# A change to a kernel

A Trainium2 kernel in Tile. Each change is traced through the code before it is run; then its result is given, and at the end why.

## The inputs

From the reference program:

~~~python
D_MODEL = 1024
BATCH = 1
SEQ = 512
DEPTH = 1
D_RNN = D_MODEL // 2
RNN_BLOCKS = 8
RNN_BLOCK = D_RNN // RNN_BLOCKS
CONV_WIDTH = 4
LRU_C = 8.0
N_HEADS = 8
HEAD_DIM = 64
N_KV = 2
REP = N_HEADS // N_KV
D_ATT = N_HEADS * HEAD_DIM
CMP_LEN = 32
CMP_STRIDE = 16
CMP_HIDDEN = 256
SLC_BLOCK = 64
SLC_TOPK = 16
WINDOW = 512
Q_BLOCK = 64
D_FF = 4 * D_MODEL
EPS = 1e-6
NEG = -1e30
FORCED = 1e4
kernel_name = 'hybrid_rglru_nsa_block'
_drawn_inputs = setup_inputs
def setup_inputs(seed: int = 0) -> dict:
    key = jax.random.key(seed)
    ks = jax.random.split(key, 32)
    L = DEPTH
    f32 = jnp.float32
    def nrm(k, shape, scale):
        return jax.random.normal(k, shape, f32) * scale
    def gain(k, n):
        return 1.0 + 0.05 * jax.random.normal(k, (L, n), f32)
    d_in = 2 * D_RNN + D_ATT + 6 * N_KV * HEAD_DIM + 3 * N_HEADS
    u = jax.random.uniform(ks[31], (L, D_RNN), f32, minval=0.9, maxval=0.999)
    a0 = u ** (1.0 / LRU_C)
    lam = jnp.log(a0) - jnp.log1p(-a0)
    return {
        'x': nrm(ks[0], (BATCH, SEQ, D_MODEL), 1.0),
        'c': nrm(ks[1], (BATCH, D_MODEL), 1.0),
        'ada_w': nrm(ks[2], (L, D_MODEL, 6 * D_MODEL), 0.1 * D_MODEL ** -0.5),
        'ada_b': nrm(ks[3], (L, 6 * D_MODEL), 0.01),
        'pre_norm_mix': gain(ks[4], D_MODEL),
        'w_in': nrm(ks[5], (L, D_MODEL, d_in), D_MODEL ** -0.5),
        'conv_w': nrm(ks[6], (L, CONV_WIDTH, D_RNN), CONV_WIDTH ** -0.5),
        'conv_b': nrm(ks[7], (L, D_RNN), 0.01),
        'lru_wa': nrm(ks[8], (L, RNN_BLOCKS, RNN_BLOCK, RNN_BLOCK), RNN_BLOCK ** -0.5),
        'lru_ba': nrm(ks[9], (L, D_RNN), 0.01),
        'lru_wx': nrm(ks[10], (L, RNN_BLOCKS, RNN_BLOCK, RNN_BLOCK), RNN_BLOCK ** -0.5),
        'lru_bx': nrm(ks[11], (L, D_RNN), 0.01),
        'lru_lambda': lam,
        'cmp_pos_k': nrm(ks[12], (L, CMP_LEN, HEAD_DIM), 0.1),
        'cmp_w1_k': nrm(ks[13], (L, CMP_LEN * HEAD_DIM, CMP_HIDDEN), (CMP_LEN * HEAD_DIM) ** -0.5),
        'cmp_w2_k': nrm(ks[14], (L, CMP_HIDDEN, HEAD_DIM), CMP_HIDDEN ** -0.5),
        'cmp_pos_v': nrm(ks[15], (L, CMP_LEN, HEAD_DIM), 0.1),
        'cmp_w1_v': nrm(ks[16], (L, CMP_LEN * HEAD_DIM, CMP_HIDDEN), (CMP_LEN * HEAD_DIM) ** -0.5),
        'cmp_w2_v': nrm(ks[17], (L, CMP_HIDDEN, HEAD_DIM), CMP_HIDDEN ** -0.5),
        'norm_rnn_out': gain(ks[18], D_RNN),
        'norm_att_out': gain(ks[19], D_ATT),
        'w_out': nrm(ks[20], (L, D_RNN + D_ATT, D_MODEL), (D_RNN + D_ATT) ** -0.5),
        'post_norm_mix': gain(ks[21], D_MODEL),
        'pre_norm_mlp': gain(ks[22], D_MODEL),
        'w_ff1': nrm(ks[23], (L, D_MODEL, D_FF), D_MODEL ** -0.5),
        'w_ff2': nrm(ks[24], (L, D_FF, D_MODEL), D_FF ** -0.5),
        'post_norm_mlp': gain(ks[25], D_MODEL),
    }
def setup_inputs(seed=0):
    import zlib
    import numpy as np
    out = dict(_drawn_inputs(seed))
    spreads = {}
    factors = {'lru_ba': 47.487, 'lru_bx': 31.379, 'cmp_pos_k': 8.0}
    for name, (base, spread) in spreads.items():
        noise = np.random.default_rng([zlib.crc32(name.encode()), seed]).standard_normal(out[name].shape)
        drawn = base * np.exp(spread * noise) if base else spread * noise
        out[name] = __import__('jax').numpy.asarray(drawn.astype(out[name].dtype))
    for name, factor in factors.items():
        out[name] = (out[name] * factor).astype(out[name].dtype)
    return out
~~~

## The kernel

This version passes the check below. Parts that the changes do not touch are left out, as marked.

~~~python
from contextlib import ExitStack
import concourse.bass as bass
import concourse.tile as tile
from concourse import mybir
F32 = mybir.dt.float32
F32R = mybir.dt.float32r
I32 = mybir.dt.int32
AF = mybir.ActivationFunctionType
ALU = mybir.AluOpType
PSUM = bass.MemoryType.PSUM
P = 128
S = 512
D = 1024
NT = 4
KD = 8
DFF = 4096
NF = DFF // P
NEG = -1e30
BIG = 3e38
# ... lines 20 to 26 stand in the diff
PART_BUFS = 4
SYNC = 0.17
TABLES = {AF.Exp: ("exp",), AF.Tanh: ("exp", "sigmoid", "gelu"), AF.Sigmoid: ("sigmoid",), AF.Sqrt: ("sqrt",),
          AF.Gelu_apprx_tanh: ("gelu",)}
DMA_LAT = 2.0
class Clocks:
# ... lines 33 to 39 left out
    def tile(self, pool, tag, bufs, shape, dtype, name):
        t = pool.tile(shape, dtype, tag=tag, bufs=bufs, name=name)
        key = t.tensor.name
        ring = self.slots.setdefault((id(pool), tag), [])
        if len(ring) < bufs:
            self.base[key] = 0.0
        else:
            old = ring.pop(0)
            self.base[key] = self.last(old)
            self.boxes.pop(old, None)
        ring.append(key)
        return t
# ... lines 52 to 69 left out
    def ready(self, *aps):
        r = 0.0
        for ap in aps:
            p0, p1, lo, hi = self.box(ap)
            for b in self.boxes.get(ap.tensor.name, ()):
                if b[0] < p1 and p0 < b[1] and b[2] < hi and lo < b[3]:
                    r = max(r, b[4])
        return r
    def issue(self, eng, cost, outs, ins):
# ... lines 79 to 95 left out
        done = end + (DMA_LAT if eng == "dma" else 0.0)
# ... lines 97 to 108 left out
    def mm(self, out, lhs, rhs, start, stop):
        n = out.free_size()
        fast = 1 if rhs.dtype == F32R and n >= 256 else 4
        self.issue("pe", n * fast / 2400 + 0.002, [out], [lhs, rhs])
        self.nc.tensor.matmul(out, lhs, rhs, start=start, stop=stop)
    def turn(self, out, src, ident):
        self.issue("pe", out.free_size() / 1175, [out], [src])
        self.nc.tensor.transpose(out, src, ident)
    def act(self, out, src, func, scale=1.0, bias=0.0, accum_out=None):
        ins = [src] + [a for a in (scale, bias) if not isinstance(a, float)]
        outs = [out] + ([accum_out] if accum_out is not None else [])
        cost = 0.05 + out.free_size() / 1200 + 0.043 * (src.space != PSUM) + 0.05 * (len(ins) + len(outs) - 2)
        if func in TABLES and self.table not in TABLES[func]:
            self.table = TABLES[func][0]
            self.free["act"] += 1.3
        self.issue("act", cost, outs, ins)
        kw = {} if accum_out is None else {"accum_out": accum_out}
        self.nc.scalar.activation(out, src, func, scale=scale, bias=bias, **kw)
# ... lines 127 to 144 left out
    def dve(self, what, out, *args, **kw):
        self.elem("dve", what, out, *args, **kw)
    def pool(self, what, out, *args, **kw):
        self.elem("pool", what, out, *args, **kw)
    def load(self, out, src):
        self.free["dge"] = max(self.free["dge"], 0.0) + 0.47
        self.free["dma"] = max(self.free["dma"], self.free["dge"])
        self.issue("dma", out.free_size() * out.shape[0] * 4 / 360000.0, [out], [src])
        self.nc.sync.dma_start(out, src)
class Stream:
    def __init__(self, gen):
        self.gen, self.want, self.done = gen, None, False
        self.advance()
    def ready(self):
        return float("inf") if self.done else self.want()
    def advance(self):
        try:
# ... lines 162 to 168 stand in the diff
        r = [s.ready() for s in lead]
        k = next((i for i, v in enumerate(r) if v <= now + 0.02), None)
        if k is None:
            k = min(range(len(r)), key=lambda i: r[i]) if r else None
# ... lines 173 to 183 stand in the diff
                    break
                s.advance()
class Weights:
    def __init__(self, clk, pool):
        self.clk, self.pool, self.jobs, self.index = clk, pool, [], {}
        self.loaded, self.parts, self.raw_live, self.part_live = {}, {}, [], []
        self.l = self.s = 0
        self.done = False
    def add(self, name, n, loads, split=True):
        self.index[name] = len(self.jobs)
        self.jobs.append((name, n, loads, split))
# ... lines 195 to 200 left out
    def ready(self):
        a = self.action()
        if a == "load":
            return 0.0
        if a is None:
            return float("inf")
        name, n, _, split = self.jobs[self.s]
        if not split:
            return 0.0
        c = self.clk
        return max(c.ready(self.loaded[name][:, :n]), c.slot(self.pool, "hi", PART_BUFS),
                   c.slot(self.pool, "lo", PART_BUFS), min(c.free["act"], c.free["dve"]))
    def load(self):
        name, _, loads, _ = self.jobs[self.l]
        raw = self.clk.tile(self.pool, "raw", RAW_BUFS, [P, 1024], F32, f"raw_{name}")
        for view, src in loads:
            self.clk.load(view(raw), src)
        self.loaded[name] = raw
        self.raw_live.append(name)
        self.l += 1
    def split(self):
        name, n, _, split = self.jobs[self.s]
        raw = self.loaded[name]
# ... lines 224 to 234 left out
    def advance(self):
        getattr(self, self.action())()
# ... lines 237 to 249 left out
def split_f32(c, hi, lo, src):
    n = hi.free_size()
    sb = src.space != PSUM
    if c.free["act"] + n / 1200 + 0.05 <= c.free["dve"] + n / (1900 if sb else 930) or not sb:
        c.act(hi, src, AF.Copy)
    else:
        c.dve("tensor_copy", hi, src)
    if sb and max(c.free["pool"], c.ready(hi)) + n / 450 < max(c.free["dve"], c.ready(hi)) + n / 930 + 0.1:
        c.pool("tensor_sub", lo, src, hi.bitcast(F32))
    else:
        c.dve("tensor_sub", lo, src, hi.bitcast(F32))
# ... lines 261 to 267 stand in the diff
    ctx = ExitStack()
    x, out = x[0], out[0]
    ada_w, w_in, w_out, w_ff1, w_ff2 = ada_w[0], w_in[0], w_out[0], w_ff1[0], w_ff2[0]
    count = [0]
    def nm(s):
        count[0] += 1
        return f"{s}_{count[0]}"
    const = ctx.enter_context(tc.tile_pool(name="const", bufs=1))
    wts = ctx.enter_context(tc.tile_pool(name="wts", bufs=1))
# ... lines 277 to 279 left out
    mp = mp_ctx.enter_context(tc.tile_pool(name="mp", bufs=1))
# ... lines 281 to 286 left out
    events = set()
    INF = float("inf")
    def bank(tag):
        return clk.tile(psum, tag, banks[tag], [P, 512], F32, nm(tag))
    def bank_free(tag):
        return clk.slot(psum, tag, banks[tag])
    def small(pl, tag, bufs, shape, dtype=F32):
# ... lines 294 to 299 stand in the diff
        v = t.rearrange("p a b -> p (a b)")[:, :2048].rearrange("p (a b) -> p a b", a=2)
        return [v[:, 0, :], v[:, 1, :]]
# ... lines 302 to 308 stand in the diff
        else:
            dve("tensor_copy", out, src)
    def tok(t):
        return slice(t * P, (t + 1) * P)
    def half(n):
        return slice(n * 512, n * 512 + 512)
# ... lines 315 to 321 stand in the diff
    load(vec1[V_PM:V_PM + 8, :], rows(pre_norm_mix))
    load(vec1[V_AB:V_AB + 48, :], rows(ada_b))
    xt = []
    for h in range(2):
        xt += halves(r8())
    ident = const.tile([P, P], F32, name="ident")
# ... lines 328 to 331 left out
    ones = const.tile([P, P], F32, name="ones")
# ... lines 333 to 349 left out
    cols = const.tile([P, 64], F32, name="cols")
    dve("tensor_copy", cols, pv1[:, :64])
    sil = const.tile([P, 8], F32, name="sil")
    cc = cols[:, V_C:V_C + 8]
    act(sil, cc, AF.Exp, scale=-1.0)
# ... lines 355 to 357 left out
    ab1 = const.tile([P, 48], F32, name="ab1")
# ... lines 359 to 370 left out
    V = [mp.tile([P, 4, 64], F32, name=f"V{t}") for t in range(NT)]
    VC = [mp.tile([32, 64], F32, name=f"VC{g}") for g in range(2)]
    attT = mp.tile([P, 4, 512], F32, name="attT")
    eg1 = [mp.tile([P, 3, 2, 4], F32, name=f"eg{t}") for t in range(NT)]
    hh = [hp.tile([P, 512], F32R, name=f"hh{k}") for k in range(KD)]
    hl = [hp.tile([P, 512], F32R, name=f"hl{k}") for k in range(KD)]
    W = Weights(clk, wts)
# ... lines 378 to 400 stand in the diff
        for n in range(2):
            for k2 in range(2):
                r0 = hf_ * 512 + k2 * 256
                W.add(f"o{hf_}{n}{k2}", 1024, [(lambda r: r.rearrange("p (k c) -> p k c", k=2),
                                               w_out[r0:r0 + 256, half(n)].rearrange("(k p) c -> p k c", p=P))])
    for f in range(NF):
        column_job(f"f{f}", w_ff1, f * P)
    for f in range(NF):
        W.add(f"d{f}", 1024, [(lambda r: r, w_ff2[tok(f), :])])
    def norm_x(t):
        ss = scol()
        act(ar_tile(), xt[t], AF.Square, accum_out=ss)
        rstd_of(ss, D)
        dve("tensor_scalar", xt[t], xt[t], ss, None, op0=ALU.mult)
    def ada_load(j, kh):
        w = p_tile()[:, :1024]
        wv = w.rearrange("p (k s q) -> p k s q", k=4, s=2)
        for s in range(2):
            src = ada_w[kh * 512:(kh + 1) * 512, s * D + j * P:s * D + (j + 1) * P]
            load(wv[:, :, s, :], src.rearrange("(k p) q -> p k q", p=P))
# ... lines 421 to 427 stand in the diff
                dve("tensor_scalar", acc, src, sil[:, 0:1], None, op0=ALU.mult)
            else:
                dve("scalar_tensor_tensor", acc, src, sil[:, k:k + 1], acc, op0=ALU.mult, op1=ALU.add)
        return acc
    accs = {}
    def prep_h(j, at):
        acc = accs.pop(j)
        pt = bank("tp")
        for t in range(NT):
            turn(pt[:, tok(t)], xt[t][:, tok(j)], ident)
        ps = bank("tp")
# ... lines 439 to 444 left out
        hf = pt_tile(F32)
        act(hh[j], pt, AF.Identity, bias=sa[:, 0:1], scale=sa[:, 1:2])
        act(hf, pt, AF.Identity, bias=sa[:, 0:1], scale=sa[:, 1:2])
# ... lines 448 to 452 left out
    wave = [bank("f"), bank("f"), bank("s"), bank("s"), bank("s"), bank("pv")]
    def first_wave():
        at = {0: [ada_load(0, 0)]}
# ... lines 456 to 459 left out
        at[1] = [ada_load(1, kh) for kh in range(2)]
# ... lines 461 to 469 left out
        at[2] = [ada_load(2, kh) for kh in range(2)]
        accs[1] = ada_chain(at[1], None, 0)
        prep_h(0, at)
        for j in range(KD):
# ... lines 474 to 478 left out
            if not last:
                if j + 2 < KD:
                    W.load()
                if j + 3 < KD:
                    at[j + 3] = [ada_load(j + 3, kh) for kh in range(2)]
                W.split()
                prep_h(j + 1, at)
                for n in range(6):
                    mm(wave[n], wgt[1][:, sl[n]], hh[j], False, False)
# ... lines 488 to 494 stand in the diff
            if j == 1:
                load(vec2[V_CB:V_CB + 4, :], rows(conv_b))
                load(vec2[V_BA:V_BA + 4, :], rows(lru_ba))
# ... lines 498 to 503 stand in the diff
            if j >= 5:
                while W.action() == "load" and W.l < KD + 3:
                    W.load()
                if j < 7:
                    W.split()
# ... lines 509 to 514 left out
    def q_evac(n, ps):
        for e in range(2):
            h = 2 * n + e
            act(Q[h][0:64, :], ps[64 * e:64 * e + 64, :], AF.Copy, scale=2.0 ** (h + 1) / 8.0)
        for e in range(2):
            h = 2 * n + e
            dve("scalar_tensor_tensor", Q[h][64:128, :], ps[64 * e:64 * e + 64, :], 2.0 ** (h + 1) / 8.0,
                Q[h][0:64, :].bitcast(F32), op0=ALU.mult, op1=ALU.subtract)
    def k_evac(ps, which):
        later = []
        for g in range(2):
# ... lines 526 to 530 left out
            k2 = K2[g][:, c0:c0 + 512].rearrange("p (a b) -> p a b", b=P)
# ... lines 532 to 534 left out
        for k2, src, k1 in later:
            for rs in (slice(0, 64), slice(64, 128)):
                dve("tensor_sub", k2[rs], src, k1[rs].bitcast(F32))
    kk = r8().rearrange("p a b -> p (a b)")[:, :2048].rearrange("p (v g t) -> p v g t", v=2, g=2)
    def kk_evac(v, on_dve):
        for g in range(2):
            for par in range(2):
                dst = kk[64 * par:64 * par + 64, v, g, 0:512 - par]
                src = wave[2 + v][64 * g:64 * g + 64, par:512]
                if on_dve:
# ... lines 545 to 551 stand in the diff
    cmt = mp.tile([P, 768], F32, name="cmt")
# ... lines 553 to 564 stand in the diff
                    src = kk[:, v, g, 16 * lh:16 * lh + 496].rearrange("p (c l two) -> p l c two", l=8,
                                                                      two=2)[:, :, :, 0]
                    p0 = V_PK + 16 * v + 8 * lh
                    pb = col2[:, p0:p0 + 8].unsqueeze(2).to_broadcast([P, 8, 31])
                    dve("tensor_add", blk[:, v, 8 * lh:8 * lh + 8, 32 * g:32 * g + 31], src, pb)
        events.add("blk")
# ... lines 571 to 579 stand in the diff
            yield lambda: max(W.when(name), clk.ready(hh[k], hl[k]), bank_free("f") if k == 0 else 0.0)
            if k == 0:
                w, ps = W.get(name), bank("f")
            mm3(ps, (w[0][:, tok(k)], w[1][:, tok(k)]), (hh[k], hl[k]), k == 0, k == KD - 1)
        W.drop(name)
# ... lines 585 to 591 stand in the diff
                    ps = bank(tag)[:, :280]
                wb = W.get(f"v{k // 3}")
                sl = slice((k % 3) * 280, (k % 3) * 280 + 280)
                mm(ps, hh[k][:, tok(t)], wb[0][:, sl], k == 0, False)
                mm(ps, hh[k][:, tok(t)], wb[1][:, sl], False, False)
                mm(ps, hl[k][:, tok(t)], wb[0][:, sl], False, k == KD - 1)
                if t == NT - 1 and k in (2, 5, 7):
                    W.drop(f"v{k // 3}")
            src = ps[:, :256].rearrange("p (a b) -> p a b", b=64)
            act(V[t], src, AF.Copy)
            e = eg1[t].rearrange("p b g r -> p (b g r)")
            act(e, ps[:, 256:280], AF.Exp, scale=-1.0)
            dve("tensor_scalar", e, e, 1.0, None, op0=ALU.add)
    def compress(v):
        for l4 in range(4):
            yield after("blk", lambda: max(W.when(f"c{v}{l4}"), bank_free("f") if l4 == 0 else 0.0))
            if l4 == 0:
                ph = bank("f")
            rv = W.get(f"c{v}{l4}").rearrange("p (l j) -> p l j", l=4)
            for l in range(4):
                ll = 4 * l4 + l
                mm(ph[:64, :256], blk[:, v, ll, :], rv[:, l, :], ll == 0, ll == 15)
            W.drop(f"c{v}{l4}")
# ... lines 615 to 617 left out
    def compress_out(hids):
# ... lines 619 to 632 left out
        pc2 = bank("tp")
        for g in range(2):
            for a in range(2):
                mm(pc2[:32, 64 * g:64 * g + 64], hidT[:, 1, a, 32 * g:32 * g + 32], w2t[:, 1, a, 0:64], a == 0, a == 1)
        for g in range(2):
            act(VC[g], pc2[:32, 64 * g:64 * g + 64], AF.Copy)
        events.add("vc")
# ... lines 640 to 684 stand in the diff
        yt = halves(r8()) + halves(r8())
        late["y"] = yt
        for n in range(2):
            for t in range(NT):
                for k in range(4):
                    nmw = f"o0{n}{k // 2}"
                    yield lambda: max(W.when(nmw), clk.ready(late["rh"][k], late["rl"][k]),
# ... lines 692 to 703 left out
        for t in range(NT):
            for n in range(2):
                for k in range(4):
# ... lines 707 to 712 left out
                    wk = [w[z][:, half(k % 2)] for z in range(2)]
                    mm3(ps, (Q[k][:, tok(t)], Q[4 + k][:, tok(t)]), wk, k == 0, k == 3)
                    if t == NT - 1 and k % 2:
                        W.drop(nmw)
                dve("scalar_tensor_tensor", yt[t][:, half(n)], ps, late["ra"][t], yt[t][:, half(n)],
                    op0=ALU.mult, op1=ALU.add)
            events.add(f"y{t}")
# ... lines 720 to 759 stand in the diff
            for e in range(2):
                load(wbt[64 * e:64 * e + 64, m, :, 64 * e:64 * e + 64],
                     w[0].rearrange("(c two) i j -> two i c j", two=2)[e])
        yield after("blk")
        lam = col2[:, V_LAM:V_LAM + 4]
        nl, e_, s_, s2, po, res = (sp[:, k, :] for k in range(6))
        dve("tensor_scalar", nl, lam, -1.0, None, op0=ALU.mult)
# ... lines 767 to 784 left out
        for ct in range(4):
            yield after(f"x{ct}", lambda: clk.ready(rnn["xpad"][:, ct, 3:515]))
            xpad = rnn["xpad"]
            if ct == 0:
                xc = rnn["xc"] = r8()
# ... lines 790 to 792 left out
            for j in range(3):
                yield lambda: 0.0
                k = V_CW + 4 * j + ct
                dve("scalar_tensor_tensor", o, xpad[:, ct, j:j + 512], col2[:, k:k + 1], o,
                    op0=ALU.mult, op1=ALU.add)
        events.add("xc")
        yield after("ri")
# ... lines 800 to 813 stand in the diff
            dve("scalar_tensor_tensor", o, rt[:, ct, :512], 1.0, tt[:, ct, :512], op0=ALU.add, op1=ALU.mult)
            yield lambda: 0.0
            dve("tensor_scalar", o, o, -1.0, 1.0, op0=ALU.mult, op1=ALU.add)
        yield lambda: clk.free["act"]
        for ct in range(4):
            act(tt[:, ct, :512], tt[:, ct, :512], AF.Sqrt)
        for ct in range(4):
# ... lines 821 to 823 left out
            pool("tensor_mul", o, o, it[:, ct, :512])
        for ct in range(4):
            yield lambda: clk.ready(tt[:, ct, :512])
            dve("tensor_tensor_scan", it[:, ct, :512], at[ct], tt[:, ct, :512], 0.0, op0=ALU.mult, op1=ALU.add)
        yield after("g", lambda: clk.free["act"])
        gt = rnn["g"]
        for ct in range(4):
# ... lines 831 to 846 stand in the diff
            for ct in range(4):
                mm(ps[:, t:t + 1], sq[ct][:, tok(t)], ones[:, 0:1], ct == 0, ct == 3)
        r = scol(4)
        dve("tensor_copy", r, ps[:, 0:4])
# ... lines 851 to 876 stand in the diff
            return [(384, 288)]
        if i == 1:
            return [(256, 288), (K_W, 256)]
# ... lines 880 to 885 left out
    def att_scores():
        for u, (g, i, pair) in enumerate(units):
            base = 128 * (3 - i)
            segs = ((K_C, K_W), (base, K_C), (K_W, K_W + P * (i + 1)))
            tiles = []
            for e in range(2):
                h = 4 * g + 2 * pair + e
                slope = 2.0 ** -(h + 1)
                ch = seg_chunks(i)
                def can():
                    if u >= 2 and f"u{u - 2}" not in events or "vc" not in events or "wave" not in events:
                        return INF
                    if g == 0 and f"q{pair}" not in events:
                        return INF
                    return max(clk.ready(Q[h], K1[g], K2[g]), clk.slot(psum, "s", 3, len(ch)), clk.slot(mp, "p", 4))
                yield can
                if e == 0:
                    mx = small(mp, "mx", 3, [P, 2, 4])
                    sm = small(mp, "sm", 3, [P, 3, 2])
                pt = p_tile()
                tiles.append(pt)
                seen = {}
                for c0, n in ch:
# ... lines 909 to 911 left out
                    for si, (a, b) in enumerate(segs):
# ... lines 913 to 915 left out
                        src, dst = ps[:, lo - c0:hi - c0], pt[:, lo - base:hi - base]
                        if si == 0:
                            bias = ctab[:, i, :]
                        else:
                            src = src.rearrange("p (a b) -> p a b", b=P)
                            dst = dst.rearrange("p (a b) -> p a b", b=P)
                            nb = (hi - lo) // P
                            k0 = 3 - i + (lo - K_W) // P
                            bias = tab[:, ::-1, :][:, 0:nb, :] if si == 1 else tab[:, k0:k0 + nb, :]
                        col = mx[:, e, si:si + 1] if hi == b else mx[:, e, 3:4]
# ... lines 926 to 941 left out
    def att_values():
        left = dict.fromkeys(range(NT), 4)
        for u, (g, i, pair) in enumerate(units):
# ... lines 945 to 950 left out
            turned = []
            pv = None
            todo = list(range(0, nb, 2))
            while todo or turned:
# ... lines 955 to 961 left out
                if todo and len(turned) < 2:
# ... lines 963 to 966 left out
                    tp = bank("tp")
# ... lines 968 to 974 left out
                else:
# ... lines 976 to 979 left out
                    for bi, (c0, w, v) in enumerate(sub):
                        o = bi * 256
                        mm(pv, v, ph[:w, o:o + 256], b0 + bi == 0, b0 + bi == nb - 1)
            ft = 2 * g + pair
            for e in range(2):
                act(attT[64 * e:64 * e + 64, ft, tok(i)], pv[:, e * P:(e + 1) * P], AF.Copy)
            events.add(f"u{u}")
            left[i] -= 1
            if left[i] == 0:
# ... lines 989 to 997 stand in the diff
        act(sq.rearrange("p (a b) -> p a b", b=P), attT[:, :, tok(t)], AF.Square)
        ps = bank("tp")
        for k in range(4):
            mm(ps[:, 0:1], sq[:, tok(k)], ones[:, 0:1], k == 0, k == 3)
        r = scol()
        dve("tensor_copy", r, ps[:, 0:1])
        rstd_of(r, 512)
        late.setdefault("ra", {})[t] = r
# ... lines 1006 to 1015 stand in the diff
    h2l = [fp.tile([P, 512], F32R, name=f"h2l_{k}") for k in range(KD)]
# ... lines 1017 to 1035 stand in the diff
        for th in range(2):
            ts2 = slice(th * 256, th * 256 + 256)
            for f in range(HALVES):
                for k in range(KD):
                    yield after(f"t{2 * th + 1}", lambda: max(
                        W.when(f"f{f}"), clk.ready(h2[k][:, ts2], h2l[k][:, ts2]),
                        bank_free("f" if f < 1 else "s") if (k, th) == (0, 0) else 0.0))
                    if (k, th) == (0, 0):
                        pss[f] = bank("pv" if f == 0 else "s")
                    w = W.get(f"f{f}")
                    mm3(pss[f][:, ts2], (w[0][:, tok(k)], w[1][:, tok(k)]), (h2[k][:, ts2], h2l[k][:, ts2]),
                        k == 0, k == KD - 1)
                if th == 1:
# ... lines 1049 to 1055 stand in the diff
    fT = [ff.tile([P, 512], F32, name=f"fT{f}") for f in range(NF)]
    def relu2(f, ps):
        act(fT[f], ps, AF.Relu)
        pool("tensor_mul", fT[f], fT[f], fT[f])
    def up():
        for f in range(HALVES):
            relu2(f, ffs["first"][f])
        for f in range(HALVES, NF):
            for k in range(KD):
                yield lambda: max(W.when(f"f{f}"), bank_free("f") if k == 0 else 0.0)
                if k == 0:
                    w, ps = W.get(f"f{f}"), bank("f")
                mm3(ps, (w[0][:, tok(k)], w[1][:, tok(k)]), (h2[k], h2l[k]), k == 0, k == KD - 1)
# ... lines 1069 to 1075 stand in the diff
            k = f - (NF - G_LAST)
            fh, fl = h2[k], h2l[k]
        else:
            fh = small(ff, "fh", 2, [P, 512], F32R)
            fl = small(ff, "fl", 2, [P, 512], F32R)
        act(fh, fT[f], AF.Copy)
# ... lines 1082 to 1100 left out
    def down_all():
# ... lines 1102 to 1116 left out
        for t in range(NT):
            for k in range(G_LAST):
                f = NF - G_LAST + k
                yield lambda: max(W.when(f"d{f}"), clk.ready(*last[k]))
# ... lines 1121 to 1127 stand in the diff
        'lru_bx', 'lru_lambda', 'cmp_pos_k', 'cmp_w1_k', 'cmp_w2_k', 'cmp_pos_v', 'cmp_w1_v', 'cmp_w2_v',
        'norm_rnn_out', 'norm_att_out', 'w_out', 'post_norm_mix', 'pre_norm_mlp', 'w_ff1', 'w_ff2',
        'post_norm_mlp']
def kernel(**inputs):
    import numpy as np
    import concourse.bacc as bacc
    from concourse.bass_utils import run_bass_kernel_spmd
    nc = bacc.Bacc("TRN2", target_bir_lowering=False, num_devices=1)
    arrays, args = {}, []
    for name in _INS:
        a = np.ascontiguousarray(inputs[name])
        arrays[f"in_{name}"] = a
        args.append(nc.dram_tensor(f"in_{name}", a.shape, mybir.dt.from_np(a.dtype), kind="ExternalInput").ap())
    args.append(nc.dram_tensor("out_0", (1, S, D), F32, kind="ExternalOutput").ap())
# ... lines 1142 to 1145 left out
~~~

## The check

Each version is built for the chip and then run in the instruction-level simulator with its race detector on. The run must end, and the outputs must be finite and agree with the reference within bounds. A version can fail by a data race, a semaphore race, a deadlock, NaN or inf, wrong values, a read of memory that it has not written, or a refusal by the build. The simulator fills memory that was never written with NaN and refuses most reads of bytes that still belong to an earlier tile. Tile gives a tile its slot at its first write; tiles of one tag take their slots in the order in which the code first writes them, while other ready work may be reordered; a deadlock over slots is found when the kernel is built.

## Change 1, to the kernel above

~~~diff
--- before.py
+++ after.py
@@ -20,7 +20,7 @@
 EPS = 1e-6
 C_G, C_X, C_Q, C_KC, C_VC, C_KS, C_VS, C_KW, C_VW = 0, 512, 1024, 1536, 1664, 1792, 1920, 2048, 2176
 V_C, V_PM, V_AB = 0, 8, 16
-V_NR, V_NA, V_CW, V_CB, V_BA, V_BX, V_LAM, V_PK, V_PV = 0, 4, 8, 24, 28, 32, 36, 40, 56
+V_NR, V_NA, V_CW, V_CB, V_BA, V_BX, V_LAM, V_PK, V_PV, V_P2 = 0, 4, 8, 24, 28, 32, 36, 40, 56, 72
 K_C, K_W, K_END = 512, 544, 1056
 G_LAST = 4
 RAW_BUFS = 3
@@ -162,7 +162,7 @@
             self.want = next(self.gen)
         except StopIteration:
             self.done = True
-def run_streams(clk, lead, back, until, slack=0.0):
+def run_streams(clk, lead, back, until):
     inf = float("inf")
     while not until():
         now = clk.free["pe"]
@@ -173,11 +173,11 @@
         if k is not None and r[k] < inf:
             lead[k].advance()
         else:
-            b = [s for s, _ in back if s.ready() < inf]
+            b = [s for s, _, _ in back if s.ready() < inf]
             if not b:
                 raise RuntimeError("stuck")
             min(b, key=lambda s: s.ready()).advance()
-        for s, eng in back:
+        for s, eng, slack in back:
             for _ in range(4):
                 v = max(s.ready(), clk.free[eng] if eng else 0.0)
                 if v > clk.free["pe"] + slack:
@@ -261,7 +261,7 @@
 def block_kernel(tc, x, c, ada_w, ada_b, pre_norm_mix, w_in, conv_w, conv_b, lru_wa, lru_ba, lru_wx,
                  lru_bx, lru_lambda, cmp_pos_k, cmp_w1_k, cmp_w2_k, cmp_pos_v, cmp_w1_v, cmp_w2_v,
                  norm_rnn_out, norm_att_out, w_out, post_norm_mix, pre_norm_mlp, w_ff1, w_ff2,
-                 post_norm_mlp, out, dbg=None):
+                 post_norm_mlp, out):
     nc = tc.nc
     clk = Clocks(nc)
     mm, turn, act, dve, pool, load = clk.mm, clk.turn, clk.act, clk.dve, clk.pool, clk.load
@@ -294,6 +294,8 @@
         return clk.tile(pl, tag, bufs, shape, dtype, nm(tag))
     def ar_tile():
         return small(wts, "ar", 2, [P, 1024])
+    def w8():
+        return small(mp, "w8", 1, [P, 2048])
     def r8():
         return small(rp, "r8", 4, [P, 4, 515])
     def halves(t):
@@ -302,7 +304,7 @@
     def p_tile():
         return small(mp, "p", 4, [P, K_END])
     def pt_tile(dt):
-        return small(mp, "pt", 6, [P, 512], dt)
+        return small(mp, "pt", 4, [P, 512], dt)
     def evac(out, src):
         if clk.free["act"] <= clk.free["dve"] + 0.1:
             act(out, src, AF.Copy)
@@ -315,7 +317,7 @@
     def after(ev, fn=None):
         return lambda: INF if ev not in events else (fn() if fn else 0.0)
     vec1 = const.tile([64, P], F32, name="vec1")
-    vec2 = const.tile([72, P], F32, name="vec2")
+    vec2 = const.tile([80, P], F32, name="vec2")
     def rows(v):
         return v.rearrange("o (a b) -> (o a) b", b=P)
     load(vec1[V_C:V_C + 8, :], rows(c))
@@ -378,23 +380,25 @@
     for j in range(KD):
         W.add(f"a{j}", 768, [(lambda r: r[:, 0:640], w_in[tok(j), C_Q + 256:C_VS]),
                              (lambda r: r[:, 640:768], w_in[tok(j), C_KW:C_VW])])
+    def column_job(name, w, col):
+        W.add(name, 1024, [(lambda r: r.rearrange("p (k c) -> p k c", k=8),
+                            w[:, col:col + P].rearrange("(k p) c -> p k c", p=P))])
+    for ct in range(2):
+        column_job(f"x{ct}", w_in, C_X + ct * P)
+    for v in range(2):
+        for l4 in range(4):
+            src = (cmp_w1_k, cmp_w1_v)[v][0][l4 * 512:(l4 + 1) * 512, :]
+            W.add(f"c{v}{l4}", 1024, [(lambda r: r.rearrange("p (l j) -> p l j", l=4),
+                                       src.rearrange("(l p) j -> p l j", p=P))], split=False)
+    for ct in range(2, 4):
+        column_job(f"x{ct}", w_in, C_X + ct * P)
     for b, nk in enumerate((3, 3, 2)):
         src = w_in[b * 384:b * 384 + nk * P, :].rearrange("(k p) c -> p k c", p=P)
         def vw(a, e, nk=nk):
             return lambda r: r[:, :nk * 280].rearrange("p (k c) -> p k c", k=nk)[:, :, a:e]
         W.add(f"v{b}", nk * 280, [(vw(0, 128), src[:, :, C_VS:C_KW]), (vw(128, 280), src[:, :, C_VW:C_VW + 152])])
-    for v in range(2):
-        for l4 in range(4):
-            src = (cmp_w1_k, cmp_w1_v)[v][0][l4 * 512:(l4 + 1) * 512, :]
-            W.add(f"c{v}{l4}", 1024, [(lambda r: r.rearrange("p (l j) -> p l j", l=4),
-                                       src.rearrange("(l p) j -> p l j", p=P))], split=False)
-    def column_job(name, w, col):
-        W.add(name, 1024, [(lambda r: r.rearrange("p (k c) -> p k c", k=8),
-                            w[:, col:col + P].rearrange("(k p) c -> p k c", p=P))])
     for n in range(2):
         column_job(f"q{n}", w_in, C_Q + n * P)
-    for ct in range(4):
-        column_job(f"x{ct}", w_in, C_X + ct * P)
     for ct in range(4):
         column_job(f"g{ct}", w_in, C_G + ct * P)
     for hf_ in range(2):
@@ -421,7 +425,7 @@
         return w.rearrange("p (k n) -> p k n", k=4)
     def ada_chain(tiles, acc, part):
         if acc is None:
-            acc = small(mp, "aacc", 2, [P, 256])
+            acc = small(wts, "aacc", 2, [P, 256])
         for k in range(4 * part, 4 * part + 4):
             src = tiles[k // 4][:, k % 4, :]
             if k == 0:
@@ -488,7 +492,7 @@
                 for n in range(6):
                     mm(wave[n], wgt[0][:, sl[n]], hl[j], False, False)
             else:
-                for n in (2, 3, 4, 5, 0, 1):
+                for n in range(6):
                     mm(wave[n], wgt[1][:, sl[n]], hh[j], False, False)
                     mm(wave[n], wgt[0][:, sl[n]], hl[j], False, True)
             W.drop(f"a{j}")
@@ -498,6 +502,7 @@
             if j == 2:
                 load(vec2[V_BX:V_BX + 4, :], rows(lru_bx))
                 load(vec2[V_LAM:V_LAM + 4, :], rows(lru_lambda))
+                load(vec2[V_P2:V_P2 + 8, :], rows(pre_norm_mlp))
             if j == 3:
                 for v0, pe_ in ((V_PK, cmp_pos_k), (V_PV, cmp_pos_v)):
                     load(vec2[v0:v0 + 16, :], pe_[0].rearrange("(l two) d -> l (two d)", two=2))
@@ -545,7 +550,7 @@
                     dve("tensor_copy", dst, src)
                 else:
                     act(dst, src, AF.Copy)
-    col2 = const.tile([P, 72], F32, name="col2")
+    col2 = const.tile([P, 80], F32, name="col2")
     blkt = r8()
     blk = blkt.rearrange("p a b -> p (a b)")[:, :2048].rearrange("p (v l c) -> p v l c", v=2, l=16)
     nc.gpsimd.memset(blkt.rearrange("p a b -> p (a b)")[:, :2048], 0.0)
@@ -553,12 +558,15 @@
     w2t = cmt[:, 0:512].rearrange("p (a b q) -> p a b q", a=2, b=2)
     hidT = cmt[:, 512:768].rearrange("p (a b q) -> p a b q", a=2, b=2)
     def after_wave():
+        q_evac(2, wave[0])
         kk_evac(0, False)
         kk_evac(1, True)
         yield lambda: 0.0
+        q_evac(3, wave[1])
         pv2 = bank("tp")
-        turn(pv2[:, :72], vec2, ident[:72, :72])
-        dve("tensor_copy", col2, pv2[:, :72])
+        turn(pv2[:, :80], vec2, ident[:80, :80])
+        dve("tensor_copy", col2, pv2[:, :80])
+        yield lambda: 0.0
         for v in range(2):
             for g in range(2):
                 for lh in range(2):
@@ -571,9 +579,6 @@
         yield lambda: 0.0
         k_evac(wave[4], "s")
         k_evac(wave[5], "w")
-        yield lambda: 0.0
-        q_evac(2, wave[0])
-        q_evac(3, wave[1])
         events.add("wave")
     def proj(name):
         for k in range(KD):
@@ -585,7 +590,7 @@
         return ps
     def values():
         for t in range(NT):
-            tag = "tp" if t < 2 else "f"
+            tag = "f"
             for k in range(KD):
                 yield lambda: max(W.when(f"v{k // 3}"), bank_free(tag) if k == 0 else 0.0)
                 if k == 0:
@@ -640,45 +645,53 @@
     rnn = {}
     late = {}
     yp_ctx = ExitStack()
+    yp_ = []
+    def x_proj(ct):
+        ps = yield from proj(f"x{ct}")
+        act(rnn["xpad"][:, ct, 3:515], ps, AF.Copy)
+        events.add(f"x{ct}")
+    def gates():
+        yield after("xc", lambda: clk.ready(rnn["xc"]))
+        rnn["r"], rnn["i"] = r8(), r8()
+        for m, (dst, vb) in enumerate(((rnn["r"], V_BA), (rnn["i"], V_BX))):
+            for c4 in range(4):
+                yield lambda: bank_free("f")
+                ps = bank("f")
+                mm(ps, rnn["wbd"][:, m, c4, :], rnn["xc"][:, c4, :512], True, True)
+                act(dst[:, c4, :512], ps, AF.Sigmoid, bias=col2[:, vb + c4:vb + c4 + 1])
+        events.add("ri")
     def projections():
         for hf_ in range(2):
             load(w2t[:, 0, :, hf_ * 64:hf_ * 64 + 64], cmp_w2_k[0].rearrange("(a p) d -> p a d", p=P))
         load(w2t[:, 1, :, 0:64], cmp_w2_v[0].rearrange("(a p) d -> p a d", p=P))
-        yield from values()
+        rnn["xpad"] = r8()
+        nc.gpsimd.memset(rnn["xpad"][:, :, 0:3], 0.0)
+        yield from x_proj(0)
+        yield from x_proj(1)
         hids = []
         for v in range(2):
             hids.append((yield from compress(v)))
-        q_evac(0, (yield from proj("q0")))
-        events.add("q0")
+        yield from x_proj(2)
         yield from compress_out(hids)
-        q_evac(1, (yield from proj("q1")))
-        events.add("q1")
-        rnn["xpad"] = r8()
-        nc.gpsimd.memset(rnn["xpad"][:, :, 0:3], 0.0)
-        for ct in range(4):
-            ps = yield from proj(f"x{ct}")
-            act(rnn["xpad"][:, ct, 3:515], ps, AF.Copy)
-            events.add(f"x{ct}")
+        yield from x_proj(3)
+        yield from values()
+        yield from gates()
+        for n in range(2):
+            q_evac(n, (yield from proj(f"q{n}")))
+            events.add(f"q{n}")
         for ct in range(4):
             ps = yield from proj(f"g{ct}")
             if ct == 0:
+                yield after("ixc")
                 rnn["g"] = r8()
             act(rnn["g"][:, ct, :512], ps, AF.Copy)
-            if ct == 0:
-                yield after("xc", lambda: clk.ready(rnn["xc"]))
-                rnn["r"], rnn["i"] = r8(), r8()
-                for m, (dst, vb) in enumerate(((rnn["r"], V_BA), (rnn["i"], V_BX))):
-                    for c4 in range(4):
-                        ps = bank("f")
-                        mm(ps, rnn["wbd"][:, m, c4, :], rnn["xc"][:, c4, :512], True, True)
-                        act(dst[:, c4, :512], ps, AF.Sigmoid, bias=col2[:, vb + c4:vb + c4 + 1])
-                events.add("ri")
         events.add("g")
         hp_ctx.close()
         yp = yp_ctx.enter_context(tc.tile_pool(name="yp", bufs=1, side="right", reuse_waits="tile"))
+        yp_.append(yp)
         late["rh"] = [yp.tile([P, 512], F32R, name=f"rh{k}") for k in range(4)]
         late["rl"] = [yp.tile([P, 512], F32R, name=f"rl{k}") for k in range(4)]
-        for n in ("g1", "a2", "s2", "junk"):
+        for n in ("g1", "junk"):
             late[n] = yp.tile([P, D], F32, name=n + "row")
         events.add("yp")
         yield after("rh")
@@ -720,40 +733,59 @@
     def gain_split(src, gcol, hi, lo):
         act(hi, src, AF.Copy, scale=gcol)
         dve("scalar_tensor_tensor", lo, src, gcol, hi.bitcast(F32), op0=ALU.mult, op1=ALU.subtract)
-    def ada_row(part, dst, gain):
+    def ada_sum(part, n):
         tiles = []
         def fetch(k):
-            raw = ar_tile()
-            load(raw, ada_w[tok(k), part * D:(part + 1) * D])
+            raw = ar_tile().rearrange("p (k c) -> p k c", k=2)
+            load(raw, ada_w[k * 256:(k + 1) * 256, part * D + n * 512:part * D + n * 512 + 512]
+                 .rearrange("(k p) c -> p k c", p=P))
             tiles.append(raw)
         fetch(0)
+        acc = small(wts, "acc", 1, [P, 512])
         for k in range(KD):
-            if k + 1 < KD:
-                fetch(k + 1)
-            raw = tiles[k]
+            if k % 2 == 0 and k // 2 + 1 < KD // 2:
+                fetch(k // 2 + 1)
+            raw = tiles[k // 2][:, k % 2, :]
             yield lambda: clk.ready(raw)
             if k == 0:
-                dve("tensor_scalar", dst, raw, sil[:, 0:1], None, op0=ALU.mult)
+                dve("tensor_scalar", acc, raw, sil[:, 0:1], None, op0=ALU.mult)
             else:
-                dve("scalar_tensor_tensor", dst, raw, sil[:, k:k + 1], dst, op0=ALU.mult, op1=ALU.add)
-        brow = ar_tile()
-        load(brow[0:1, :], ada_b[0:1, part * D:(part + 1) * D])
-        if gain is not None:
-            grow = ar_tile()
-            load(grow, bass.AP(tensor=gain.tensor, offset=gain.offset, ap=[[0, P], [1, D]]))
+                dve("scalar_tensor_tensor", acc, raw, sil[:, k:k + 1], acc, op0=ALU.mult, op1=ALU.add)
+        return acc
+    def ada_row(part, dst, gain):
+        load(dst, bass.AP(tensor=gain.tensor, offset=gain.offset, ap=[[0, P], [1, D]]))
         for n in range(2):
-            yield lambda: max(clk.ready(dst, brow[0:1, :]), bank_free("tp"))
+            acc = yield from ada_sum(part, n)
+            brow = ar_tile()
+            load(brow[0:1, :512], ada_b[0:1, part * D + n * 512:part * D + n * 512 + 512])
+            yield lambda: max(clk.ready(acc, brow[0:1, :512]), bank_free("tp"))
             ps = bank("tp")
-            mm(ps, ones, dst[:, half(n)], True, False)
-            mm(ps, ones[0:1, :], brow[0:1, half(n)], False, True)
-            if gain is None:
-                act(dst[:, half(n)], ps, AF.Copy)
-            else:
-                dve("scalar_tensor_tensor", dst[:, half(n)], ps, 1.0, grow[:, half(n)], op0=ALU.add, op1=ALU.mult)
+            mm(ps, ones, acc, True, False)
+            mm(ps, ones[0:1, :], brow[0:1, :512], False, True)
+            dve("scalar_tensor_tensor", dst[:, half(n)], ps, 1.0, dst[:, half(n)], op0=ALU.add, op1=ALU.mult)
+    a2 = const.tile([P, 8], F32, name="a2")
+    s2 = const.tile([P, 8], F32, name="s2")
+    def ada_cols():
+        for part in (3, 4):
+            for n in range(2):
+                acc = yield from ada_sum(part, n)
+                yield lambda: max(clk.ready(acc), bank_free("tp"))
+                ps = bank("tp")
+                for j in range(4):
+                    mm(ps[:, j:j + 1], acc[:, tok(j)], ones[:, 0:1], True, True)
+                js = slice(4 * n, 4 * n + 4)
+                if part == 3:
+                    dve("tensor_add", s2[:, js], ps[:, 0:4], cols[:, V_AB + 24 + 4 * n:V_AB + 28 + 4 * n])
+                else:
+                    dve("tensor_add", a2[:, js], ps[:, 0:4], ab1[:, 32 + 4 * n:36 + 4 * n])
+                    dve("tensor_mul", a2[:, js], a2[:, js], col2[:, V_P2 + 4 * n:V_P2 + 4 * n + 4])
+        yield after("yp")
+        yield from ada_row(2, late["g1"], post_norm_mix)
+        events.add("g1")
     def vector_work():
         sp = const.tile([P, 6, 4], F32, name="sp")
         sp4 = const.tile([P, 2, 4], F32, name="sp4")
-        wbt = ar_tile().rearrange("p (m c j) -> p m c j", m=2, c=4)
+        wbt = w8()[:, :1024].rearrange("p (m c j) -> p m c j", m=2, c=4)
         rnn["wbd"] = wbt
         nc.gpsimd.memset(wbt, 0.0)
         for m, w in enumerate((lru_wa, lru_wx)):
@@ -800,14 +832,15 @@
         rt, it = rnn["r"], rnn["i"]
         for ct in range(4):
             pool("tensor_mul", it[:, ct, :512], it[:, ct, :512], xc[:, ct, :512])
+        events.add("ixc")
         tt = r8()
         for ct in range(4):
             act(tt[:, ct, :512], rt[:, ct, :512], AF.Tanh, scale=sp4[:, 0, ct:ct + 1])
         for ct in range(4):
             yield lambda: clk.free["act"]
             act(rt[:, ct, :512], rt[:, ct, :512], AF.Exp, scale=sp4[:, 1, ct:ct + 1])
-        at2 = [ar_tile(), ar_tile()]
-        at = [at2[ct // 2][:, half(ct % 2)] for ct in range(4)]
+        at = w8()
+        at = [at[:, half(ct)] for ct in range(4)]
         for ct in range(4):
             o = at[ct]
             yield lambda: clk.ready(rt[:, ct, :512], tt[:, ct, :512])
@@ -831,16 +864,13 @@
             act(gt[:, ct, :512], gt[:, ct, :512], AF.Gelu_apprx_tanh)
         for ct in range(4):
             pool("tensor_mul", it[:, ct, :512], it[:, ct, :512], gt[:, ct, :512])
-        if dbg:
-            for k in range(4):
-                load(dbg['rnnT'][k*P:(k+1)*P, :], it[:, k, :512])
         for ct in range(4):
             yield after("yp", lambda: clk.ready(it[:, ct, :512]))
             gain_split(it[:, ct, :512], col2[:, V_NR + ct:V_NR + ct + 1], late["rh"][ct], late["rl"][ct])
         yield lambda: bank_free("tp")
         ps = bank("tp")
-        sq2 = [ar_tile(), ar_tile()]
-        sq = [sq2[ct // 2][:, half(ct % 2)] for ct in range(4)]
+        sq = w8()
+        sq = [sq[:, half(ct)] for ct in range(4)]
         for ct in range(4):
             act(sq[ct], it[:, ct, :512], AF.Square)
         for t in range(NT):
@@ -851,26 +881,22 @@
         rstd_of(r, 512)
         rnn["rr"] = r
         events.add("rh")
-        yield from ada_row(2, late["g1"], post_norm_mix)
-        yield from ada_row(4, late["a2"], pre_norm_mlp)
-        yield from ada_row(3, late["s2"], None)
+    def residual():
         for t in range(NT):
             yield after(f"y{t}", lambda: clk.ready(late["y"][t]))
             y, x2 = late["y"][t], late["x2"][t]
             ss = scol()
             act(late["junk"], y, AF.Square, accum_out=ss)
             rstd_of(ss, D)
+            yield after("g1", lambda: clk.ready(late["g1"]))
             dve("tensor_mul", y, y, late["g1"])
             yield lambda: clk.ready(ss)
             dve("scalar_tensor_tensor", x2, y, ss, x2, op0=ALU.mult, op1=ALU.add)
             ss2 = scol()
-            if dbg:
-                load(dbg['x2'][tok(t), :], x2)
             act(late["junk"], x2, AF.Square, accum_out=ss2)
             rstd_of(ss2, D)
-            dve("tensor_mul", y, x2, late["a2"])
             yield lambda: clk.ready(ss2)
-            dve("scalar_tensor_tensor", y, y, ss2, late["s2"], op0=ALU.mult, op1=ALU.add)
+            dve("tensor_scalar", y, x2, ss2, None, op0=ALU.mult)
             events.add(f"h{t}")
     def seg_chunks(i):
         if i == 0:
@@ -989,9 +1015,6 @@
                 yield lambda: max(clk.ready(attT[:, ft, tok(i)]), bank_free("tp"))
                 att_finish(i)
     def att_finish(t):
-        if dbg:
-            for k in range(4):
-                load(dbg['attT'][k*P:(k+1)*P, tok(t)], attT[:, k, tok(t)])
         for k in range(4):
             gain_split(attT[:, k, tok(t)], col2[:, V_NA + k:V_NA + k + 1], Q[k][:, tok(t)], Q[4 + k][:, tok(t)])
         sq = pt_tile(F32)
@@ -1006,10 +1029,11 @@
         events.add(f"att{t}")
     AW, PR, VW = Stream(after_wave()), Stream(projections()), Stream(vector_work())
     AS, AV = Stream(att_scores()), Stream(att_values())
+    AD, RS = Stream(ada_cols()), Stream(residual())
     while not AW.done:
         AW.advance()
-        PR.advance()
-    run_streams(clk, [AV, AS, PR], [(W, None), (VW, "dve")], lambda: AV.done and "rh" in events)
+    run_streams(clk, [AV, AS, PR], [(W, None, 4.0), (VW, "dve", 6.0), (RS, "dve", 6.0), (AD, "dve", 0.0)],
+                lambda: AV.done and "rh" in events)
     mp_ctx.close()
     fp = ctx.enter_context(tc.tile_pool(name="fp", bufs=1, reuse_waits="tile"))
     h2 = [fp.tile([P, 512], F32R, name=f"h2_{k}") for k in range(KD)]
@@ -1017,19 +1041,28 @@
     g2row = fp.tile([P, D], F32, name="g2row")
     ffs = {}
     def turn_h():
-        for t in range(NT):
-            for k4 in range(2):
-                yield after(f"h{t}", lambda: max(clk.ready(late["y"][t]), bank_free("tp")))
-                y = late["y"][t]
+        for th in range(2):
+            ts2 = slice(th * 256, th * 256 + 256)
+            for k2 in range(4):
+                yield lambda: INF if f"h{2 * th + 1}" not in events else max(
+                    clk.ready(*late["y"][2 * th:2 * th + 2]), bank_free("tp"))
                 tp = bank("tp")
-                for k in range(4):
-                    turn(tp[:, tok(k)], y[:, tok(4 * k4 + k)], ident)
-                for k in range(4):
-                    act(h2[4 * k4 + k][:, tok(t)], tp[:, tok(k)], AF.Copy)
-                for k in range(4):
-                    dve("tensor_sub", h2l[4 * k4 + k][:, tok(t)], tp[:, tok(k)], h2[4 * k4 + k][:, tok(t)].bitcast(F32))
-            events.add(f"t{t}")
-        events.add("turned")
+                for k in range(2):
+                    for e in range(2):
+                        turn(tp[:, tok(2 * k + e)], late["y"][2 * th + e][:, tok(2 * k2 + k)], ident)
+                for k in range(2):
+                    kk_ = 2 * k2 + k
+                    act(h2[kk_][:, ts2], tp[:, k * 256:k * 256 + 256], AF.Identity, scale=a2[:, kk_:kk_ + 1],
+                        bias=s2[:, kk_:kk_ + 1])
+                hf = small(yp_[0], "hf", 2, [P, 512], F32)
+                for k in range(2):
+                    kk_ = 2 * k2 + k
+                    dve("tensor_scalar", hf[:, k * 256:k * 256 + 256], tp[:, k * 256:k * 256 + 256],
+                        a2[:, kk_:kk_ + 1], s2[:, kk_:kk_ + 1], op0=ALU.mult, op1=ALU.add)
+                for k in range(2):
+                    kk_ = 2 * k2 + k
+                    dve("tensor_sub", h2l[kk_][:, ts2], hf[:, k * 256:k * 256 + 256], h2[kk_][:, ts2].bitcast(F32))
+            events.add(f"t{2 * th + 1}")
     HALVES = 4
     def up_first():
         pss = {}
@@ -1049,7 +1082,8 @@
                     W.drop(f"f{f}")
         ffs["first"] = pss
     TH, UF = Stream(turn_h()), Stream(up_first())
-    run_streams(clk, [TH, PR, UF], [(W, None), (VW, "dve")], lambda: TH.done and PR.done and UF.done and VW.done)
+    run_streams(clk, [TH, PR, UF], [(W, None, 4.0), (VW, "dve", 6.0), (RS, "dve", 6.0), (AD, "dve", 0.0)],
+                lambda: all(s.done for s in (TH, PR, UF, VW, RS, AD)))
     yp_ctx.close()
     qp_ctx.close()
     ff = ctx.enter_context(tc.tile_pool(name="ff", bufs=1, side="right", reuse_waits="tile"))
@@ -1069,7 +1103,7 @@
             W.drop(f"f{f}")
             relu2(f, ps)
     G2, UP = Stream(ada_row(5, g2row, post_norm_mlp)), Stream(up())
-    run_streams(clk, [UP], [(W, None), (G2, "dve")], lambda: UP.done and G2.done)
+    run_streams(clk, [UP], [(W, None, 4.0), (G2, "dve", 0.0)], lambda: UP.done and G2.done)
     ob = {}
     def split_f(f):
         if f >= NF - G_LAST:
@@ -1121,7 +1155,7 @@
                 down(f, t, W.get(f"d{f}"), last[k])
             finish(t)
     DN = Stream(down_all())
-    run_streams(clk, [DN], [(W, None)], lambda: DN.done)
+    run_streams(clk, [DN], [(W, None, 4.0)], lambda: DN.done)
     ctx.close()
     block_kernel.planned = dict(clk.free)
 _INS = ['x', 'c', 'ada_w', 'ada_b', 'pre_norm_mix', 'w_in', 'conv_w', 'conv_b', 'lru_wa', 'lru_ba', 'lru_wx',
~~~

### Trace

1. The hunks in order.
 - Constants: `V_P2` = 72, so `vec2` and `col2` grow from 72 to 80.
 - `run_streams`: slack becomes a per-stream value; `dbg` goes.
 - New tag `w8` (mp, 1 × [P, 2048]); `pt` goes from 6 to 4; `aacc` moves from mp to wts.
 - Weight jobs are reordered to x0, x1, c*, x2, x3, v*, q*, g*.
 - The last wave runs in plain order; `vec2` rows 72..79 are loaded; `q_evac(2)` moves to the front of `after_wave` and `q_evac(3)` to just behind its first yield.
 - `values` uses bank tag "f" only.
 - `projections` is reordered; `gates` becomes a generator; event "ixc" is new.
 - `late["a2"]` and `late["s2"]` become const tiles `a2`, `s2` [P, 8], filled by `ada_cols`; `ada_sum` uses wts tag `acc`.
 - `residual` becomes its own stream and waits on "g1".
 - `turn_h` works on token pairs, applies a2 and s2, and takes `hf` in yp.

2. `vec2` rows. The ranges are 0-3, 4-7, 8-23, 24-27, 28-31, 32-35, 36-39, 40-55, 56-71 and now 72-79. `load(vec2[V_P2:V_P2 + 8, :], rows(pre_norm_mlp))` writes 1024/128 = 8 rows. `turn(pv2[:, :80], vec2, ident[:80, :80])` contracts over 80 partitions and writes [128, 80]. No NaN row remains.

3. PSUM banks. The wave takes f, f, s, s, s, pv. Can x0 take "f" while wave[0] is unread? PR's construction stops at the yield in `proj` before `bank("f")`, and AW, by its construction and its loop, drains both f banks through `q_evac` before `run_streams`. In `values`, each t takes one f bank and reads it before the next t. Between `compress(1)` and `compress_out` an x2 projection takes "f"; the old code ran the q0 projection at that same place with the same tag, so whatever `hids` holds, the demand on "f" is the same.

4. The r8 ring, 4 slots. xt takes two, `blk` and `kk` the others. xpad is the fifth, first written by PR's memset; the turns of xt are all emitted by then. xc is the sixth and takes the other xt slot. r and i come in `gates`, after compress has read `blk` and AW has read `kk`. Then g and tt. Could g ask for xc's slot while xc is still to be read by code emitted later? `yield after("ixc")` precedes g's `r8()`, and "ixc" follows the four `tensor_mul` that read xc last. xpad was last read before "xc". Both g and tt therefore find dead slots, in either order. yt takes two after "rh", when r and tt are dead and `it` has had its last read in the Square. Every release is emitted before the claim.

5. Could "ixc" stall the planner? PR emits "ri" in `gates`, well before g0. VW waits on "ri", then multiplies and adds "ixc". `gates` waits on "xc", which needs "blk" and x0..x3, emitted earlier. No cycle; while PR returns INF, the back list still offers VW.

6. `w8`, one slot. `wbt` is 2·4·128 = 1024 columns and its last reads are the `gates` matmuls, before "ri". `at = w8()` comes after "ri"; its last reader is the scan. `sq = w8()` comes after the scans, and its matmuls precede "rh". mp closes only with "rh" in events. Slices reach 2048, the tile width.

7. Weights order against consumers: x0, x1, c00..c13, x2, x3, v0..v2, q0, q1, g0..g3 matches `projections` exactly. The preload `W.l < KD + 3` now brings x0, x1, c00; c00 is unsplit and keeps its raw slot until `W.drop`, emitted in `compress`. With three raw slots full of c jobs, each drop frees one for the next load. The body of `action` is left out.

8. `ada_sum`, n = 0. `fetch(0)`; k=0 calls `fetch(1)`, filling both `ar` slots; k=2 calls `fetch(2)`, reusing tile 0, read at k=0 and 1; k=4 calls `fetch(3)`; k=6 fetches none. Row (k//2)·256 + (k%2)·128 + p pairs with `sil[:, k]`. `acc` has one slot; the next sum's first write follows the matmuls that read the old one. `brow` takes an `ar` slot whose readers are emitted. AD is done before G2 exists, so they do not share the tags at once.

9. `ada_cols`. `mm(ps[:, j:j + 1], acc[:, tok(j)], ones[:, 0:1], True, True)` gives 128 column sums. Does each start flag spoil its neighbour? The Trainium skill, on PSUM, states that first_mm clears written bits, not data, and none of these four groups accumulates afterwards. Part 3 adds `cols` at 16+24+4n, the ada_b rows for part 3. Part 4 adds `ab1[:, 32+4n]`, then multiplies by pre_norm_mlp. The lines that fill `ab1` are left out; its 48 columns and name fit 1 + ada_b. Each DVE add has one PSUM input.

10. Who writes `a2` and `s2` before `turn_h` reads them? `turn_h` waits for "h1" or "h3"; `residual` waits for "g1" before adding either; "g1" is added after both loops of `ada_cols`. The writes are therefore always traced first, and `late["g1"]` exists because of `after("yp")`.

11. `turn_h` arithmetic. th=0, k2=0: blocks 2k+e hold tile e, chunk k, so `tp[:, k*256:k*256+256]` is chunk k for tokens 0..255, matching `ts2`. The last trip, th=1, k2=3, gives chunks 6 and 7 for tokens 256..511. The high part is func(scale·x+bias), and `hf` repeats it in fp32 with two fp32 pointer scalars before the subtraction. The residual's `y = x2·rstd` times a2 plus s2 equals the old row form. "t1" and "t3" are the only t events `up_first` asks for.

12. `pt` at 4. `att_values` keeps fewer than 3 turned items and `att_finish` takes one more. If each item is one tile, the need is at most 3. The tile counts inside `compress` and `compress_out` are left out, so that part stays unseen.

13. Space. During attention mp gains 8192 (w8), loses 4096 (pt) and 2048 (aacc); wts gains 2048 (aacc) and 2048 (acc): +6144 bytes per partition. yp loses 8192 and gains 4096. const gains about 100 bytes. The wts tags seen, with 4-byte parts of 1024 columns, come to about 56 KiB. The whole cannot be formed, since the K1/K2 and table allocations are left out; the total may not be far below 208 KiB, so a refusal is possible.

14. Slack changes only the planned emission time; the gates on events and code-order releases still hold. After the reorder, "q0" comes late; AS returns INF until then and PR proceeds.

15. Weighing. No printed line yields a race, a stale read or wrong arithmetic. The riskiest new access is `a2`/`s2` in `turn_h`, closed by `yield after("g1", ...)` in `residual`. The remaining doubts are the uncounted 6 KiB and the smaller `pt` ring. The forecast is a pass.

Verdict before the run: it passes the check (chance of passing: 80 in 100).

### Result

The version read memory that it had not written, or went out of bounds.

~~~text
RuntimeError: Attempt to read data for sbuf tensor eg0_134 (id: 41) accessed memory that's uninitialized
~~~

## Trying a fix

The message says that tile `eg0`, shown as `eg0_134`, was read before it was written. Its printed writer is `values`, by `act(e, ps[:, 256:280], AF.Exp, scale=-1.0)`. The reader is left out, likely the attention code. `can` opens a unit on "vc" and "wave", and asks for "q{pair}" only `if g == 0`. The old `projections` ran `values` before `compress_out`, so "vc" implied it. The change moves `yield from values()` behind `compress_out` and `x_proj(3)`, so a `g == 1` unit, likely the first in `units`, can be traced earlier, contrary to step 14. `V` lost the same cover. The repair needs an event after `values`, tested in `can`. Restoring the old order would undo the change's schedule.

~~~diff
--- before.py
+++ after.py
@@ -676,4 +676,5 @@
         yield from x_proj(3)
         yield from values()
+        events.add("values")
         yield from gates()
         for n in range(2):
@@ -921,4 +922,6 @@
                 def can():
                     if u >= 2 and f"u{u - 2}" not in events or "vc" not in events or "wave" not in events:
+                        return INF
+                    if "values" not in events:
                         return INF
                     if g == 0 and f"q{pair}" not in events:
~~~

Every score is now traced after all writes of `eg` and `V`, and the value stream likely follows the scores, so program order gives Tile the dependency. No tile or bank is added. `projections` reaches the event through weights and "f" banks, without waiting on attention, so no cycle appears. The main risk is a second fault that the stopped simulation hid, such as values off the bounds or another lost order; the printed lines show none. Chance of passing: 85 in 100.

The patched version passed the check.

The run confirms that the read of `eg0` is gone; the patched version was not run on a chip. The exact reader was a guess at left-out lines, which a pass does not settle. That a `g == 1` unit is the first in `units` was a guess too, but the pass supports it: a first unit with `g == 0` would already have waited for "q0" or "q1", which follow the new event, and the new gate would have changed nothing. The gate is probably wider than needed, since a tile-0 unit now waits for all four tiles; the lines that would show which tiles a unit reads are left out.

## Why change 1 failed

Emission order alone puts the writer before the reader, by the code's own order of calls. Before the change "vc" carried that order. In `can` only `g == 0` units kept a substitute test, because q0 and q1 are projected after `values()`; Q[4] to Q[7] are written in `after_wave`. A chip would be harmed too: a read emitted first has no earlier write to wait for and takes old SBUF bytes.

The trace in hindsight. Step 14 is false where it says "AS returns INF until then": the test on "q0" and "q1" is made only for `g == 0` units. Its "the gates on events and code-order releases still hold" is true of the slack, but it does not cover the reorder: "vc" is still tested and no longer stands for all it had stood for. Step 7 compared the weight jobs with `projections`, and step 5 looked for a stall; neither asked who reads the output of `values`. Step 10 asked the right question, but only for `a2` and `s2`.

The printed code was enough for the suspicion, since `can` names no event of `values`; the order of `units` and the reader of `eg1` are not printed. The patched version passes with a tighter gate on `att_scores` alone, which bears out that the reader lies behind that gate.

Step 15's "No printed line yields a race, a stale read" goes too far, since the gate in `can` that lets the early read through is printed.

To carry over. When a change reorders producers inside one stream, list for each event what was written before it in the old order and no longer is, then check every gate on that event in other streams, including each branch that skips an extra wait.
